# Two-layer token model with experts, attention, pooling and feed-forward blocks

A Trainium2 kernel in Tile, and a series of changes to it. Each change is traced through the code, then its result is given.

Activations stay in SBUF as `h`, with high and low F32R parts in `xH` and `xL`; `gemm` adds three matmuls per k-block in PSUM, where tag `mm` has four one-bank slots and `a2` two two-bank slots. Weights come by sync-queue DMA into raw tiles dealt by `raw_n` over two pools, and `split_w` cuts them on the scalar and vector engines. `moe` routes the first 256 tokens, runs overflow rounds in a `For_i` loop, then runs `experts` once more, while the generator `early_ffn` computes one feed-forward part for the other 256 tokens through `fill`. `run` then calls `ffn`, `mix` and `ffn` in each of two layers, advancing side generators between loads. Tile orders conflicting accesses and hands out slots at first write, per tag in code order.

## The inputs

The reference program's inputs, by name, type and shape:

~~~text
x: float32 [1, 256, 1024]
norm_mix_g: float32 [1, 1024]
w_in: float32 [1, 1024, 4608]
w_gate: float32 [1, 1024, 2048]
b_gate: float32 [1, 2048]
w_sb_out: float32 [1, 512, 1024]
w_ret_out: float32 [1, 1024, 1024]
ret_norm_g: float32 [1, 1024]
w_out: float32 [1, 1024, 1024]
norm_ffn_g: float32 [1, 1024]
w_group_router: float32 [1, 1024, 4]
b_group_router: float32 [1, 4]
w_expert_router: float32 [1, 1024, 16]
b_expert_router: float32 [1, 16]
w_exp_gate: float32 [1, 16, 1024, 512]
w_exp_up: float32 [1, 16, 1024, 512]
w_exp_down: float32 [1, 16, 512, 1024]
norm_final_g: float32 [1024]
c_2: float32 [1, 1024]
ctx_2: float32 [1, 256, 1024]
c_ctx_2: float32 [1024]
w_ada_2: float32 [2, 1024, 9216]
b_ada_2: float32 [2, 9216]
norm_g_2: float32 [2, 3, 1024]
ffn1_up_2: float32 [2, 1024, 5632]
ffn1_down_2: float32 [2, 2816, 1024]
ffn2_up_2: float32 [2, 1024, 5632]
ffn2_down_2: float32 [2, 2816, 1024]
w_in_2: float32 [2, 1024, 1792]
w_out_2: float32 [2, 1024, 1024]
na_rpb_2: float32 [2, 4, 15, 31]
pool_w_2: float32 [2, 4, 64, 64]
pool_scale_2: float32 [2, 256]
q_norm_g_2: float32 [2, 64]
k_norm_g_2: float32 [2, 64]
final_g_2: float32 [1024]
~~~

## The kernel

This version passes the check below. Parts that the changes do not touch are left out, as marked.

~~~python
from contextlib import ExitStack
import numpy as np
import concourse.bass as bass
import concourse.tile as tile
from concourse import mybir
F32 = mybir.dt.float32
F32R = mybir.dt.float32r
I32 = mybir.dt.int32
AF = mybir.ActivationFunctionType
ALU = mybir.AluOpType
AX = mybir.AxisListType
PSUM = bass.MemoryType.PSUM
D = 1024
KD = 8
S = 256
T2 = 512
EPS = 1e-6
NFF = 22
PARTS = (6, 6, 6, 4)
EARLY = 1
NEG = -1e30
_INS = [
# ... lines 23 to 28 left out
def shape_constants():
# ... lines 30 to 68 left out
    for h in range(8):
# ... lines 70 to 75 left out
        dec[:, h] = (0.125 * np.concatenate([blk, off], axis=1)).astype(f4)
    pc = np.zeros((128, 2, 256), f4)
    for j in range(2):
        for m in range(128):
            w = (2, 4, 8, 16)[j * 2 + m // 64]
            lo = np.clip(t - w // 2, 0, 256)
            hi = np.clip(t - w // 2 + w, 0, 256)
            pc[m, j] = (1.0 / (hi - lo)).astype(f4)
    qc = 63 - p % 64
    kc = np.arange(64)
# ... lines 86 to 91 left out
    rank4 = np.tile(np.array([4, 3, 2, 1], f4), (128, 1))
# ... lines 93 to 97 left out
    c["k_dec"] = dec.reshape(128, 8 * 256)
    c["k_pool"] = pc.reshape(128, 512)
    sel = np.zeros((128, 12), f4)
    for g in range(4):
# ... lines 102 to 105 left out
    slot = np.tile(np.arange(64, dtype=f4), (128, 1))
    c["k_small"] = np.concatenate([nam, bl2, rank4, slot, sel, unit], axis=1)
    return {k: np.ascontiguousarray(v, dtype=f4) for k, v in c.items()}
VECS = (("mix", 8), ("bg", 16), ("ret", 8), ("ffn", 8), ("fin1", 8), ("fin2", 8), ("ng", 48), ("c", 8),
        ("cc", 8), ("ps", 4), ("qn", 2), ("kn", 2))
VEC_SRC = {"mix": "norm_mix_g", "bg": "b_gate", "ret": "ret_norm_g", "ffn": "norm_ffn_g",
# ... lines 112 to 123 left out
def body(tc, I, out, probe=None):
    with ExitStack() as ctx:
        try:
            Builder(tc, I, out, ctx, probe).run()
        except Stop:
            pass
def weave(main, side, n):
    for _ in main:
        for _ in range(n):
            if next(side, None) is None:
                break
    for _ in side:
        pass
def blend(main, side, n):
    due = 0.0
    for _ in main:
        due += n
        while due >= 1.0:
            next(side, None)
            due -= 1.0
    for _ in side:
        pass
class Builder:
    def __init__(self, tc, I, out, ctx, probe):
        self.tc, self.I, self.out, self.ctx, self.probe = tc, I, out, ctx, probe
        self.nc = tc.nc
        self.const = self.pool("const", 1)
        self.raw = self.pool("raw", 3)
        self.scr = self.pool("scr", 7)
        self.ps = self.pool("ps", 1, space=PSUM)
        self.raw_more, self.raw_loop, self.raw_n = None, None, 0
        self.pending, self.early, self.norm_a2 = iter(()), iter(()), False
    def pool(self, name, bufs, **k):
        return self.ctx.enter_context(self.tc.tile_pool(name=name, bufs=bufs, **k))
    def sub(self, name, bufs):
        return self.tc.tile_pool(name=name, bufs=bufs, reuse_waits="tile")
    def mm(self, name="mm"):
        return self.ps.tile([128, 512], F32, tag="mm", name=name, bufs=4)
    def a2(self, name="a2"):
        return self.ps.tile([128, 2, 512], F32, tag="a2", name=name, bufs=2)
    def s512(self, name="sc"):
        return self.scr.tile([128, 512], F32, tag="s", name=name)
    def small(self, shape, name, dt=F32):
        return self.scr.tile(shape, dt, tag="sm_" + name, name=name, bufs=2)
    def dump(self, name, ap):
        if self.probe and name == self.probe[0]:
            self.nc.sync.dma_start(self.probe[1], ap)
            raise Stop
    def rawtile(self):
        p = self.raw
        if self.raw_loop is not None:
            p = self.raw_loop
        elif self.raw_more is not None:
            p = self.raw if self.raw_n % self.raws < 3 else self.raw_more
            self.raw_n += 1
        return p.tile([128, 2048], F32, tag="raw" if p is not self.wsp else "w", name="raw")
    def load(self, src, k, cols):
        v = self.rawtile()[:, :k * cols].rearrange("p (k c) -> p k c", c=cols)
        self.nc.sync.dma_start(v, src)
        return v
    def rows(self, w, r0, k, c0, cols):
        return self.load(w[r0:r0 + 128 * k, c0:c0 + cols].rearrange("(k p) c -> p k c", p=128), k, cols)
    def split_w(self, v):
        k, cols = v.shape[1], v.shape[2]
        r = lambda t: t[:, :k * cols].rearrange("p (k c) -> p k c", c=cols)
        w = self.wsp.tile([128, 2, 1024], F32R, tag="w", name="w")
        wh, wl = r(w[:, 0, :]), r(w[:, 1, :])
        self.nc.scalar.activation(wh, v, AF.Copy)
        self.nc.vector.tensor_tensor(wl, v, wh.bitcast(F32), ALU.subtract)
        return wh, wl
    def split_a(self, hi, lo, src):
        self.nc.scalar.activation(hi, src, AF.Copy)
        self.nc.vector.tensor_tensor(lo, src, hi.bitcast(F32), ALU.subtract)
    def gemm(self, o, w, act, after=lambda k: None, ks=None):
        wH, wL = w
        n = wH.shape[1]
        mm = self.nc.tensor.matmul
        for k in ks or range(n):
            aH, aL = act(k)
            mm(o, wH[:, k, :], aH, start=(k == 0), stop=False)
            mm(o, wH[:, k, :], aL, start=False, stop=False)
            mm(o, wL[:, k, :], aH, start=False, stop=(k == n - 1))
            after(k)
    def first(self, todo, vs):
        part = lambda v: slice(v * S, (v + 1) * S)
        for w, o in todo:
            self.gemm(o[:, part(vs[0])], w, self.xact(part(vs[0])), lambda k: k % 4 == 3 and self.advance())
        self.settle()
        for v in vs[1:]:
            sl = part(v)
            some = [(w, o[:, sl]) for w, o in todo if sl.stop <= o.shape[-1]]
# ... lines 215 to 219 left out
    def xact(self, sl):
        return lambda k: (self.xH[:, k, sl], self.xL[:, k, sl])
# ... lines 222 to 230 left out
    def rsqrt(self, v, n, name):
        V = self.nc.vector
# ... lines 233 to 243 left out
    def spread(self, r, name):
        n = r.shape[-1]
        rb = self.nps(name)
        for t in range(n):
            self.nc.tensor.transpose(rb[:, t * 128:(t + 1) * 128], r[:, t:t + 1].to_broadcast([128, 128]),
                                     self.ident)
        return rb[:, :n * 128]
    def rstd(self, sq):
        nc = self.nc
        ss = self.nps("ss")
        for t in range(2):
            parts = [(q, a) for q in sq for a in range(2)]
            for i, (q, a) in enumerate(parts):
                nc.tensor.matmul(ss[:, t:t + 1], q[:, a * S + t * 128:a * S + (t + 1) * 128], self.ones[:, 0:1],
                                 start=(i == 0), stop=(i == len(parts) - 1))
        m = self.small([128, 2], "nv")
        nc.vector.tensor_scalar(m, ss[:, :2], 1.0 / D, EPS, ALU.mult, ALU.add)
        return self.rsqrt(m, 2, "nr")
    def apply(self, v, rb, A, B, js=range(KD)):
        nc = self.nc
        sl = slice(v * S, (v + 1) * S)
        for j in js:
            t = self.s512("xt")[:, :S]
            nc.vector.scalar_tensor_tensor(t, self.h[:, j, sl], A(j), rb, ALU.mult, ALU.mult)
            hi, lo = self.xH[:, j, sl], self.xL[:, j, sl]
            if B is None:
                self.split_a(hi, lo, t)
            else:
                nc.scalar.activation(hi, t, AF.Identity, bias=B(j))
                nc.vector.scalar_tensor_tensor(lo, t, B(j), hi.bitcast(F32), ALU.add, ALU.subtract)
    def square(self, v, i, sq):
# ... lines 275 to 277 left out
        nc.scalar.activation(t.rearrange("p (j t) -> p j t", j=2), hs, AF.Square)
        if sq and i < 3:
            a = self.s512("sqa")
            nc.gpsimd.tensor_tensor(a, sq.pop(), t, ALU.add)
# ... lines 282 to 293 left out
    def nps(self, name):
        return self.a2(name)[:, 0, :] if self.norm_a2 else self.mm(name)
    def advance(self, n=1):
        for _ in range(n):
            if next(self.pending, None) is None:
                break
    def settle(self):
        for _ in self.pending:
            pass
    def setup(self):
        nc, I = self.nc, self.I
        C = self.const
        sqc = C.tile([128, 896], F32, name="sqc")
# ... lines 307 to 310 left out
        self.h = C.tile([128, KD, T2], F32, name="h")
        self.xH = C.tile([128, KD, T2], F32R, name="xH")
        self.xL = C.tile([128, KD, T2], F32R, name="xL")
# ... lines 314 to 321 left out
        k = C.tile([128, 209], F32, name="ksmall")
# ... lines 323 to 325 left out
        self.sT = C.tile([128, KD, 64], F32, name="sT")
        nc.vector.memset(self.sT, 0.0)
        self.wr = C.tile([128, KD, 20], F32, name="wr")
# ... lines 329 to 332 left out
        self.br = C.tile([128, 20], F32, name="br")
# ... lines 334 to 336 left out
        self.fin2 = C.tile([128, KD, 2], F32, name="fin2")
# ... lines 338 to 340 left out
        self.mods = C.tile([128, 2, 72, 2], F32, name="mods")
        self.amod = C.tile([128, 2, 3, KD, 2], F32, name="amod")
        self.gmod = C.tile([128, 2, 3, KD, 2], F32, name="gmod")
# ... lines 344 to 367 left out
    def token_tiles(self, src):
        xs = [[self.s512("xt") for q in range(2)] for t in range(2)]
        for t in range(2):
            for q in range(2):
                self.nc.sync.dma_start(xs[t][q], src[0, t * 128:(t + 1) * 128, q * 512:(q + 1) * 512])
        return xs
# ... lines 374 to 383 left out
    def vector_rows(self):
        nc, I = self.nc, self.I
        rows = self.s512("vrows")[:, :128]
        nc.scalar.dma_start(rows, I["vec_rows"])
        brow = self.s512("brow")[:72, :256].rearrange("p (l c) -> p l c", l=2)
        nc.scalar.dma_start(brow, I["b_ada_2"].rearrange("l (r c) -> r l c", c=128))
        return rows, brow
    def vectors(self, rows, brow):
# ... lines 392 to 396 left out
        self.vT = C.tile([128, 128], F32, name="vT")
# ... lines 398 to 400 left out
        self.bT = C.tile([128, 2, 72], F32, name="bT")
# ... lines 402 to 405 left out
    def vec(self, name, j, n=1):
        o = self.voff[name] + j
        return self.vT[:, o:o + n]
    def ada(self, l, n, on_vector):
        V, mm = self.nc.vector, self.nc.tensor.matmul
        ps = self.mm("ada_ps")
        late = []
        def flush(keep):
            while len(late) > keep:
                acc, u = late.pop(0)
                for v in range(2):
                    r = 2 * u + v
                    g = r % 4
                    mm(ps[g * 32:(g + 1) * 32, :], self.unit[:, 31 - r:63 - r], acc[v],
                       start=(u < 2), stop=(u > 3))
        for u in range(6):
            c = 6 * n + u
            if on_vector:
                acc = [self.acc.tile([128, 512], F32, tag=f"acc{v}", name=f"acc{v}") for v in range(2)]
            for kh in range(2):
                w = self.rows(self.I["w_ada_2"][l], kh * 512, 4, c * 512, 512)
                for g in range(4):
                    k = kh * 4 + g
                    if on_vector:
                        for v in range(2):
                            s = self.sT[:, k, 30 + v:31 + v]
                            if k == 0:
                                ins = V.tensor_scalar(acc[v], w[:, g, :], s, None, ALU.mult)
                            else:
                                ins = V.scalar_tensor_tensor(acc[v], w[:, g, :], s, acc[v], ALU.mult, ALU.add)
                            self.tc.keep_in_program_order(ins)
                        yield True
                    else:
                        mm(ps[g * 32:(g + 1) * 32, :], self.sT[:, k, 30 - 2 * u:62 - 2 * u], w[:, g, :],
                           start=(u == 0 and kh == 0), stop=(u == 5 and kh == 1))
                if not on_vector:
                    yield True
            if on_vector:
                late.append((acc, u))
                flush(1)
                yield True
        flush(0)
        yield True
        sb = self.s512("ada_s")
        V.tensor_copy(sb, ps)
        yield True
        pt = self.mm("ada_t")
        for q in range(4):
            mm(pt[:, q * 12:q * 12 + 12], sb[:, q * 128:(q + 1) * 128], self.sel, start=True, stop=True)
        for v in range(2):
            V.tensor_tensor(self.mods[:, l, n * 24:n * 24 + 24, v].rearrange("p (u q) -> p u q", q=4),
                            pt[:, :48].rearrange("p (q u v) -> p u q v", q=4, v=2)[:, :, :, v],
                            self.bT[:, l, n * 24:n * 24 + 24].rearrange("p (u q) -> p u q", q=4), ALU.add)
        for v in range(2):
            V.scalar_tensor_tensor(
                self.amod[:, l, n, :, v], self.mods[:, l, (3 * n + 1) * 8:(3 * n + 2) * 8, v], 1.0,
                self.vec("ng", (l * 3 + n) * 8, 8), ALU.add, ALU.mult)
        V.tensor_scalar(self.gmod[:, l, n], self.mods[:, l, (3 * n + 2) * 8:(3 * n + 3) * 8, :],
                        1.0 if n == 1 else 0.5, None, ALU.mult)
        yield True
    def adas(self, *lns):
        for l, n in lns:
            yield from self.ada(l, n, True)
    def ffn(self, l, n, up, dn, vs, side, pace, after):
        nc = self.nc
        self.raw_n, self.raws = 0, 7
        if len(vs) == 1:
            self.settle()
        N = 256 * len(vs)
        full = slice(0, N)
        half = lambda v: slice(v * S, (v + 1) * S)
        with self.sub("hid", 8) as hp, self.sub("rawf", 4) as self.raw_more, \
                self.sub("acc", 2) as self.acc:
            f0 = 0
            for pi, nf in enumerate(PARTS):
                hid = []
                full_n = 256 * len(vs)
                N = 256 if l + n == 0 and pi == EARLY else full_n
                full = slice(0, N)
                for c in range(nf // 2):
                    c0 = (f0 + 2 * c) * 128
                    va = self.rows(up, 0, KD, c0, 256)
                    vb = self.rows(up, 0, KD, NFF * 128 + c0, 256)
                    todo = []
                    for i in range(2):
                        cs = slice(i * 128, (i + 1) * 128)
                        p = self.a2("pab")
                        todo.append((self.split_w(va[:, :, cs]), p[:, 0, :]))
                        todo.append((self.split_w(vb[:, :, cs]), p[:, 1, :]))
                        if pi == 0 and c == 0 and i == 0 and len(vs) == 2:
                            continue
                        if len(todo) == 4:
                            self.first(todo, vs)
                        else:
                            for w, o in todo:
                                self.gemm(o[:, full], w, self.xact(full))
                        for z in range(0, len(todo), 2):
                            pa, pb = todo[z][1][:, full], todo[z + 1][1][:, full]
                            s = self.s512("fs")[:, full]
                            nc.scalar.activation(s, pa, AF.Silu)
                            t = self.s512("ft")[:, full]
                            nc.vector.tensor_tensor(t, s, pb, ALU.mult)
                            hH, hL = (hp.tile([128, 256 * len(vs)], F32R, tag=x, name=x)[:, full]
                                      for x in ("hH", "hL"))
                            self.split_a(hH, hL, t)
                            hid.append((hH, hL))
                        todo = []
                        for _ in range(pace[0] if N == full_n else 2):
                            next(side, None)
                if pi < len(PARTS) - 1:
                    for dc in range(4):
                        v = self.rows(dn, f0 * 128, nf, dc * 256, 256)
                        for i in range(2):
                            w = self.split_w(v[:, :, i * 128:(i + 1) * 128])
                            p = self.mm("pd")
                            self.gemm(p[:, full], w, lambda f: hid[f])
                            for v2 in range(N // S):
                                self.residual(p[:, half(v2)], 2 * dc + i, l, n, v2)
                        for _ in range(pace[1] if N == full_n else 1):
                            next(side, None)
                else:
                    for _ in side:
                        pass
                    ws = [self.split_w(self.rows(dn, f0 * 128, nf, dc * 256, 256)) for dc in range(4)]
                    for v in sorted(vs):
                        sq = []
                        for d in range(KD):
                            cs = slice(d % 2 * 128, d % 2 * 128 + 128)
                            w = [z[:, :, cs] for z in ws[d // 2]]
                            p = self.mm("pd")[:, :S]
# ... lines 536 to 540 left out
                        self.settle()
                        if after is not None:
                            self.pending = self.normed(*after, v, sq)
                        else:
                            self.sq = sq
                f0 += nf
            self.raw_more = None
    def residual(self, p, d, l, n, v):
        hs = self.h[:, d, v * S:(v + 1) * S]
        self.nc.vector.scalar_tensor_tensor(hs, p, self.gmod[:, l, n, d, v:v + 1], hs, ALU.mult, ALU.add)
    def to_tokens(self, src, dst, nt, ch0):
        nc = self.nc
        p = self.mm("tt")
        for t in range(nt):
            nc.tensor.transpose(p[:, t * 128:(t + 1) * 128], src[:, t * 128:(t + 1) * 128], self.ident)
        nc.scalar.activation(dst[:, 0:nt, ch0:ch0 + 128],
                             p[:, :128 * nt].rearrange("p (t c) -> p t c", c=128), AF.Copy)
    def block1(self):
        nc, I = self.nc, self.I
        w_in = I["w_in"][0]
        act = self.xact(slice(0, S))
        drain = lambda g: [None for _ in g]
        def chain(*gens):
            for g in gens:
                yield from g
        with self.sub("wsp1", 4) as self.wsp, self.sub("b1", 1) as P:
            dec = P.tile([128, 8, 256], F32, name="dec")
            nc.gpsimd.dma_start(dec, I["k_dec"].rearrange("p (h c) -> p h c", h=8))
            rot = P.tile([128, 512], F32, name="rot1")
            nc.gpsimd.dma_start(rot, I["k_rot"][:, :512])
            cos, sin = rot[:, :256], rot[:, 256:]
            ysH = P.tile([128, 4, S], F32R, name="ysH")
            ysL = P.tile([128, 4, S], F32R, name="ysL")
            rv = P.tile([128, 2, 1024], F32, name="rvt")
            rq = P.tile([128, 4, S], F32, name="rq")
            rk = P.tile([128, 4, S], F32, name="rk")
            rg = self.h[:, :, S:]
            yrH, yrL = self.xH[:, :, S:], self.xL[:, :, S:]
            def vcons(dst):
                def f(t, p):
                    s = self.s512("vs")[:, :S]
                    nc.vector.tensor_copy(s, p)
                    self.to_tokens(s, dst, 2, t * 128)
                return f
# ... lines 585 to 595 left out
            with self.sub("sb", 1) as Q, self.sub("sbw", 2) as W:
                sbc = Q.tile([128, 2, 384], F32, name="sbc")
# ... lines 598 to 600 left out
                q = Q.tile([128, 4, S], F32, name="sbq")
                kt = Q.tile([128, 4, S], F32, name="sbk")
                v = Q.tile([128, 2, 512], F32, name="sbv")
# ... lines 604 to 607 left out
                drain(self.proj(w_in, 0, KD, 1024, 4, act, S, vcons(v)))
                hs = [slice(0, 64), slice(64, 128)]
                def sb1(hp):
                    z = self.a2("sbz")
# ... lines 612 to 617 left out
                    zs = W.tile([128, 2, 384], F32, name="zs")
                    nc.vector.tensor_copy(zs, z[:, :, :384])
                    l = W.tile([128, 2, 384], F32, tag="lw", name="lk")
# ... lines 621 to 623 left out
                    sp = W.tile([128, 2, 384], F32, name="sp")
# ... lines 625 to 628 left out
                def sb2(zs, sp):
# ... lines 630 to 634 left out
                    wt = W.tile([128, 2, 384], F32, tag="lw", name="wt")
# ... lines 636 to 666 left out
                def both():
                    side = self.ada(0, 0, False)
                    for z in main:
                        next(side, None)
                        yield z
                    for _ in side:
                        yield True
                weave(both(), sb(), 1)
            with self.sub("rt", 1) as G, self.sub("rtw", 2) as W:
                gates = G.tile([128, 16, S], F32, name="gates")
                ys = G.tile([128, 8, S], F32, name="ys")
                hs = [slice(0, 64), slice(64, 128)]
                def ret():
                    ss = self.mm("yss")
                    prev = None
                    for hp in range(5):
                        st = None
                        if hp < 4:
# ... lines 685 to 691 left out
                            st = W.tile([128, 2, 384], F32, name="st")
# ... lines 693 to 695 left out
                            yield True
                        if prev is not None:
                            g = hp - 1
                            y = self.mm("ry")
                            for a in range(2):
                                vs = slice((2 * g + a) * 128, (2 * g + a + 1) * 128)
                                o = a * 256
                                nc.tensor.matmul(y[:, o:o + 256], rv[:, 0, vs], prev[:, a, :256],
                                                 start=True, stop=False)
                                nc.tensor.matmul(y[:, o + 128:o + 256], rv[:, 1, vs], prev[:, a, 256:384],
                                                 start=False, stop=True)
                            yv = ys[:, 2 * g:2 * g + 2, :]
# ... lines 708 to 739 left out
                def mcons(t, p):
                    s = self.s512("ms")[:, :S]
                    nc.vector.tensor_tensor(s, p, gates[:, 8 + t, :], ALU.mult)
                    nc.vector.tensor_tensor(s, gates[:, t, :], s, ALU.add)
                    self.split_a(mH[:, t, :], mL[:, t, :], s)
# ... lines 745 to 755 left out
                def logits(k):
                    for t in range(2):
                        nc.tensor.matmul(lg[:, t * 20:t * 20 + 20], self.h[:, k, t * 128:(t + 1) * 128],
                                         self.wr[:, k, :], start=(k + t == 0), stop=(k + t == KD))
                def hcons(t, p):
                    hs = self.h[:, t, :S]
                    nc.vector.tensor_tensor(hs, hs, p, ALU.add)
                    if t % 2:
                        self.square(0, t // 2, hsq)
                    if t > 1:
                        logits(t - 2)
# ... lines 767 to 773 left out
    def sbout(self, gates, act):
        nc = self.nc
        gv = gates.rearrange("p t s -> p (t s)")
        for i in range(4):
            nc.scalar.activation(gv[:, i * 1024:(i + 1) * 1024], gv[:, i * 1024:(i + 1) * 1024], AF.Sigmoid)
        yield from self.proj(self.I["w_sb_out"][0], 0, 4, 0, 8, act, S,
                             lambda t, p: nc.vector.tensor_tensor(gates[:, t, :], p, gates[:, t, :], ALU.mult))
    def moe(self):
        nc, I = self.nc, self.I
        V = nc.vector
        self.raw_n, self.raws = 0, 7
        with self.sub("hn", 1) as Q, self.sub("hide", PARTS[EARLY]) as E, self.sub("moe", 1) as P, \
                self.sub("wspe", 2) as self.wsp, self.sub("moew", 1) as W, self.sub("rawm", 4) as self.raw_more:
            hH = [Q.tile([128, 1024], F32R, name=f"hnH{t}") for t in range(2)]
            hL = [Q.tile([128, 1024], F32R, name=f"hnL{t}") for t in range(2)]
            rs = self.rs
            self.early = self.early_ffn(E)
            self.fill(3)
            comb, sel = self.route(self.lg, rs, P)
            self.fill(3)
            pp = self.mm("pos")
            nc.tensor.matmul(pp[:, 0:16], self.before, sel[:, 0, :], start=True, stop=True)
            nc.tensor.matmul(pp[:, 16:32], self.before, sel[:, 1, :], start=True, stop=False)
            nc.tensor.matmul(pp[:, 16:32], self.ones, sel[:, 0, :], start=False, stop=True)
            for t in range(2):
                nc.tensor.matmul(pp[:, 32:48], self.ones, sel[:, t, :], start=(t == 0), stop=(t == 1))
            mc = P.tile([128, 1], F32, name="mc")
            V.tensor_reduce(mc, pp[:, 32:48], AX.X, ALU.max)
            mi = P.tile([128, 1], I32, name="mi")
            V.tensor_scalar(mi, mc, -1.0, None, ALU.add)
            V.tensor_scalar(mi, mi, 6, None, ALU.logical_shift_right)
            pos = P.tile([128, 2, 16], F32, name="pos")
            V.scalar_tensor_tensor(pos, pp[:, :32].rearrange("p (t e) -> p t e", t=2), 1.0, sel,
                                   ALU.add, ALU.mult)
            V.tensor_scalar(pos, pos, -1.0, None, ALU.add)
            for t in range(2):
                for q in range(2):
                    p = self.a2("hnt")[:, 0, :] if q else self.mm("hnt")
                    for j in range(4):
                        nc.tensor.transpose(p[:, j * 128:(j + 1) * 128],
                                            self.h[:, q * 4 + j, t * 128:(t + 1) * 128], self.ident)
                    hi, lo = hH[t][:, q * 512:(q + 1) * 512], hL[t][:, q * 512:(q + 1) * 512]
                    nc.scalar.activation(hi, p, AF.Copy, scale=rs[:, t:t + 1])
                    V.scalar_tensor_tensor(lo, p, rs[:, t:t + 1], hi.bitcast(F32), ALU.mult, ALU.subtract)
            self.fill(10)
            self.gates_of_route()
            more = nc.values_load(mi[0:1, 0:1], min_val=0, max_val=3)
            order = [(p, c) for p in range(8) for c in range(12)]
            ready = {pc: self.expert_chunk(*pc) for pc in order[:5]}
            pos2 = P.tile([128, 2, 16], F32, name="pos2")
            V.tensor_copy(pos2, pos)
            self.raw_loop = self.wsp
            with self.tc.For_i(0, more, 1):
                V.tensor_scalar(pos2, pos2, -64.0, None, ALU.add)
                for _ in self.experts(pos2, comb, hH, hL, P, W, {}):
                    pass
            self.raw_loop = None
            for _ in self.experts(pos, comb, hH, hL, P, W, ready):
                pass
            for _ in self.early:
                pass
            self.raw_more = None
        self.pending = self.two_norms(self.sums)
    def fill(self, n):
        for _ in range(n):
            next(self.early, None)
    def early_ffn(self, E):
        nc, I = self.nc, self.I
        up, dn = I["ffn1_up_2"][0], I["ffn1_down_2"][0]
        f0, nf = sum(PARTS[:EARLY]), PARTS[EARLY]
        sl = slice(S, 2 * S)
        hid = []
        def fetch(c):
            c0 = (f0 + 2 * c) * 128
            return [self.rows(up, 0, KD, m + c0, 256) for m in (0, NFF * 128)]
        nxt = fetch(0)
        for c in range(nf // 2):
            cur, nxt = nxt, fetch(c + 1) if 2 * c + 2 < nf else None
            for i in range(2):
# ... lines 853 to 855 left out
                    for ks in (range(4), range(4, KD)):
                        self.gemm(p[:, m * S:(m + 1) * S], w, self.xact(sl), ks=ks)
                        if m == 0 or ks[0] == 0:
                            yield True
                s, t = self.s512("fs")[:, :S], self.s512("ft")[:, :S]
                nc.scalar.activation(s, p[:, :S], AF.Silu)
                nc.vector.tensor_tensor(t, s, p[:, S:], ALU.mult)
                hid.append([E.tile([128, S], F32R, tag=x, name=x) for x in ("eH", "eL")])
                self.split_a(*hid[-1], t)
                yield True
        for dc in range(4):
            v = self.rows(dn, f0 * 128, nf, dc * 256, 256)
            for i in range(2):
                w = self.split_w(v[:, :, i * 128:(i + 1) * 128])
                p = self.mm("pd")[:, :S]
                self.gemm(p, w, lambda f: hid[f])
                self.residual(p, 2 * dc + i, 0, 0, 1)
                yield True
    def expert_chunk(self, p, c):
        I = self.I
        e = 2 * p + c % 2
        if c < 8:
            return self.rows(I[("w_exp_gate", "w_exp_up")[c // 4]][0, e], c // 2 % 2 * 512, 4, 0, 512)
        return self.rows(I["w_exp_down"][0, e], (c - 8) // 2 * 256, 2, 0, 1024)
    def experts(self, pos, comb, hH, hL, P, W, ready):
        nc, I = self.nc, self.I
        V = nc.vector
        mm = nc.tensor.matmul
        G = self.xH[:, :, :S].rearrange("p (t k) s -> p t k s", t=2)
        GT = self.xL[:, :, :S]
        xg = {}
        def chunk(p, c):
            w = ready.pop((p, c), None)
            return w if w is not None else self.expert_chunk(p, c)
        def gather(n):
            for t in range(2):
# ... lines 892 to 895 left out
            xg[n] = P.tile([128, KD, 256], F32, tag="xg", name="xg", bufs=2)
            for k2 in range(KD // 2):
                p = self.mm("xgp")
                for i in range(2):
                    cs = slice((2 * k2 + i) * 128, (2 * k2 + i + 1) * 128)
                    o = p[:, i * 256:(i + 1) * 256]
                    mm(o, hH[0][:, cs], gs[0], start=True, stop=False)
                    mm(o, hL[0][:, cs], gs[0], start=False, stop=False)
                    mm(o, hH[1][:, cs], gs[1], start=False, stop=False)
                    mm(o, hL[1][:, cs], gs[1], start=False, stop=True)
                for i in range(2):
                    k = 2 * k2 + i
                    if i:
                        nc.scalar.activation(xg[n][:, k, :], p[:, i * 256:(i + 1) * 256], AF.Copy,
                                             scale=self.vec("ffn", k))
                    else:
                        V.tensor_scalar(xg[n][:, k, :], p[:, i * 256:(i + 1) * 256], self.vec("ffn", k), None,
                                        ALU.mult)
        gf = lambda t, p, a=0, n=128: G[:, t, p // 2, p % 2 * 128 + a:p % 2 * 128 + a + n].bitcast(F32)
        gs = P.tile([128, 8], F32, name="gs")
        def slot_gates(n):
# ... lines 917 to 928 left out
            nc.scalar.activation(GT[:, 2 * n:2 * n + 2, :], pt.rearrange("p (i s) -> p i s", i=2), AF.Copy)
        both = ((0,), (1,)) if self.raw_loop is not None else ((0, 1),)
        gather(0)
        for p in range(8):
            es = (2 * p, 2 * p + 1)
            pr = self.a2("egu")
            for m in range(2):
                for kh in range(2):
                    for aa in both:
                        w = {a: chunk(p, m * 4 + kh * 2 + a) for a in aa}
                        for kk in range(4):
                            for a in aa:
                                mm(pr[a * 64:a * 64 + 64, m, :],
                                   xg[p // 2][:, kh * 4 + kk, es[a] % 4 * 64:es[a] % 4 * 64 + 64], w[a][:, kk, :],
                                   start=(kh == 0 and kk == 0), stop=(kh == 1 and kk == 3))
                    if self.raw_loop is None:
                        self.fill(1)
            if p % 2 == 0:
                slot_gates(p // 2)
# ... lines 948 to 955 left out
            hT = W.tile([128, 4, 128], F32, name="hT", bufs=2)
            V.tensor_copy(hT, pt.rearrange("p (f s) -> p f s", f=4))
            y = self.a2("ey")
            for fh in range(2):
                for aa in both:
                    w = {a: chunk(p, 8 + fh * 2 + a) for a in aa}
                    for ff in range(2):
                        f = fh * 2 + ff
                        for n in range(2):
                            for a in aa:
                                mm(y[a * 64:a * 64 + 64, n, :], hT[:, f, a * 64:a * 64 + 64],
                                   w[a][:, ff, n * 512:(n + 1) * 512], start=(f == 0), stop=(f == 3))
                if self.raw_loop is None:
                    self.fill(1)
            yH = W.tile([128, 1024], F32R, name="yH")
            yL = W.tile([128, 1024], F32R, name="yL")
# ... lines 972 to 994 left out
    def two_norms(self, ss):
        V = self.nc.vector
# ... lines 997 to 1021 left out
    def route(self, lg, rs, P):
        nc = self.nc
        V = nc.vector
        A = lambda shape, name: P.tile(shape, F32, name="rt_" + name)
        L = A([128, 2, 20], "L")
# ... lines 1027 to 1056 left out
        def spread(dst, o):
            for t in range(2):
                V.tensor_tensor(dst[:, t].rearrange("p (g e) -> p g e", g=4),
                                og[:, t, :, None].to_broadcast([128, 4, 4]),
                                o[:, t, None, :].to_broadcast([128, 4, 4]), ALU.mult)
# ... lines 1062 to 1064 left out
    def gates_of_route(self):
        nc = self.nc
        V = nc.vector
        gl, gm, m1, m2, o1, o2, comb, spread, A = self.route_gates
        d = A([128, 2, 4], "d")
        V.tensor_tensor(d, gl, gm.to_broadcast([128, 2, 4]), ALU.subtract)
        e2 = A([128, 2, 1], "e2")
        V.tensor_tensor(e2, m2, m1, ALU.subtract)
        nc.scalar.activation(d, d, AF.Exp)
        nc.scalar.activation(e2, e2, AF.Exp)
        den = A([128, 2, 1], "den")
        V.tensor_reduce(den, d, AX.X, ALU.add)
        pg = A([128, 2, 1], "pg")
        V.reciprocal(pg, den)
        dn = A([128, 2, 1], "dn")
        V.tensor_scalar(dn, e2, 1.0, None, ALU.add)
        g1 = A([128, 2, 1], "g1")
        V.reciprocal(g1, dn)
        g2 = A([128, 2, 1], "g2")
        V.tensor_tensor(g2, e2, g1, ALU.mult)
        V.tensor_tensor(g1, g1, pg, ALU.mult)
        V.tensor_tensor(g2, g2, pg, ALU.mult)
        V.tensor_tensor(o1, o1, g1.to_broadcast([128, 2, 4]), ALU.mult)
        V.tensor_tensor(o2, o2, g2.to_broadcast([128, 2, 4]), ALU.mult)
        V.tensor_tensor(o1, o1, o2, ALU.add)
        spread(comb, o1)
    def mix(self, l):
# ... lines 1092 to 1094 left out
        NX = 512 if full else 256
        with self.sub("mx", 1) as P, self.sub("mxw", 2) as W:
            def width(ct):
                return 512 if (full or ct in (2, 3, 4, 5, 12, 13)) else 256
            def weights(c):
                v = self.rows(w_in, 0, KD, c * 256, 256)
                return [self.split_w(v[:, :, i * 128:(i + 1) * 128]) for i in range(2)]
# ... lines 1102 to 1105 left out
            rot = P.tile([128, 512], F32, name="rot2")
            nc.gpsimd.dma_start(rot, I["k_rot"][:, 512:])
            cos, sin = rot[:, :256], rot[:, 256:]
            pcn = P.tile([128, 2, 256], F32, name="pcn")
            nc.gpsimd.dma_start(pcn, I["k_pool"].rearrange("p (j t) -> p j t", j=2))
            bias = P.tile([128, 2, 4, 256], F32, name="bias")
# ... lines 1112 to 1122 left out
            pw = P.tile([128, 2, 128], F32, name="pw")
# ... lines 1124 to 1127 left out
            qa = P.tile([128, 2, 512], F32, name="qa")
            ka = P.tile([128, 2, 512], F32, name="ka")
            va = P.tile([128, 4, 256], F32, name="va")
            ub = P.tile([128, 2, 2, 272], F32, name="ub")
            nc.gpsimd.memset(ub, 0.0)
            qc = P.tile([128, 5, 512], F32, name="qc")
            k2 = P.tile([128, 2, 512], F32, name="k2")
            vc = P.tile([128, 4, 128], F32, name="vc")
            oF = P.tile([128, 4, 512], F32, name="oF")
            ss = self.a2("qss").rearrange("p a b -> p (a b)")
            g8 = P.tile([128, 1], F32, name="g8")
# ... lines 1139 to 1167 left out
            def rest():
                for c in (5, 3, 0, 1, 2):
# ... lines 1170 to 1178 left out
                    if c == 3:
                        pooled.extend(self.pool_sums(ub, pcn, NX))
            def side():
                yield from self.qk_norm(l, ss, qc, k2, g8, cos, sin, full, P)
                yield from self.attend(1, qc, k2, vc, None, oF, full, W)
            def w_out(k0, n, c0, cols):
                return self.split_w(self.rows(I["w_out_2"][l], k0 * 128, n, c0, cols))
# ... lines 1186 to 1222 left out
    def qk_norm(self, l, ss, qc, k2, g8, cos, sin, full, P):
        nc = self.nc
        NX = 512 if full else 256
        sv = ss[:, :40].rearrange("p (t c a) -> p t c a", t=5, a=2)
        v = P.tile([128, 5, 4, 2], F32, name="qv")
# ... lines 1228 to 1271 left out
    def attend(self, kind, q, k, v, bias, oF, full, W):
# ... lines 1273 to 1277 left out
        def keys(hp, a):
            return k[hs[a], hp, :] if kind == 0 else k[hs[a], (2 * hp + a) // 4, :]
        def scores(hp, qt):
# ... lines 1281 to 1302 left out
            mx = W.tile([128, 4], F32, name="mx", bufs=3)[:, :n]
            nc.vector.tensor_reduce(mx, s.rearrange("p a (m k) -> p (a m) k", m=m), AX.X, ALU.max, negate=True)
            e = W.tile([128, 2, 512], F32, name="e")
            sm = W.tile([128, 4], F32, name="sm", bufs=3)[:, :n]
# ... lines 1307 to 1311 left out
            rc = W.tile([128, 4], F32, name="rc", bufs=3)[:, :n]
            nc.vector.reciprocal(rc, sm)
            dg = W.tile([128, 4, 128], F32, name="dg")
# ... lines 1315 to 1317 left out
        def values(hp, qt, e, dg, m):
            if hp not in outs:
                outs[hp] = self.mm("ao")
            o = outs[hp]
            T = self.a2("aT")
# ... lines 1323 to 1326 left out
            pT = W.tile([128, 2, 4, 128], F32, name="pT")
# ... lines 1328 to 1335 left out
            else:
                for t in range(2):
                    for j in range(2):
                        for a in range(2):
                            mm(o[hs[a], 256 + t * 128:256 + (t + 1) * 128], v[:, 2 + j, vo[a]:vo[a] + 64],
                               pT[:, a, 2 * t + j, :], start=(j == 0), stop=(j == 1))
            if qt == (2 if full else 1):
                n = 512 if full else 256
                o = outs.pop(hp)[:, :n]
                if kind == 0:
# ... lines 1346 to 1349 left out
        for hp in range(nh // 2):
            for qt in range(3 if full else 2):
                st = scores(hp, qt)
                yield True
                if prev is not None:
                    values(*prev)
                    yield True
                prev = (hp, qt) + st
        values(*prev)
    def pool_sums(self, ub, pcn, NX):
        nc = self.nc
        G = nc.gpsimd
        m = NX // 256
        ys = []
        for j in range(2):
            y = self.s512("py")[:, :NX]
            for v in range(m):
# ... lines 1367 to 1371 left out
                G.tensor_tensor(w2[lo:, 2:270], w[lo:, 1:269], w[lo:, 3:271], ALU.add)
                srcs = ((slice(0, 64), w), (slice(64, 128), w2))
                if j == 1:
                    w3 = self.s512("plc")
                    G.tensor_tensor(w3[:, 4:268], w2[:, 2:266], w2[:, 6:270], ALU.add)
                    w4 = self.s512("pld")
                    G.tensor_tensor(w4[64:, 8:264], w3[64:, 4:260], w3[64:, 12:268], ALU.add)
                    srcs = ((slice(0, 64), w3), (slice(64, 128), w4))
                yv = y[:, v * 256:(v + 1) * 256]
                for sl, sw in srcs:
# ... lines 1382 to 1393 left out
    def finish(self):
        nc = self.nc
        r = self.rstd(self.sq)
        for q in range(2):
            for j in range(4):
                hs = self.h[:, q * 4 + j, :S]
                nc.vector.tensor_scalar(hs, hs, self.vec("fin2", q * 4 + j), None, ALU.mult)
            for t in range(2):
                p = self.mm("op")
                for j in range(4):
                    nc.tensor.transpose(p[:, j * 128:(j + 1) * 128],
                                        self.h[:, q * 4 + j, t * 128:(t + 1) * 128], self.ident)
                o = self.s512("ot")
                nc.scalar.activation(o, p, AF.Copy, scale=r[:, t:t + 1])
                nc.sync.dma_start(self.out[0, t * 128:(t + 1) * 128, q * 512:(q + 1) * 512], o)
    def run(self):
        I = self.I
        self.setup()
        self.block1()
        self.moe()
        self.wsp = self.pool("wsp", 4, reuse_waits="tile")
        for l in range(2):
            side = self.adas((0, 1), (0, 2)) if l == 0 else self.adas((1, 2))
            self.ffn(l, 0, I["ffn1_up_2"][l], I["ffn1_down_2"][l], (1, 0) if l == 0 else (0, 1), side, (5, 3),
                     (l, 1))
            self.dump(f"f1_{l}", self.h)
            self.mix(l)
            side = self.adas((1, 0), (1, 1)) if l == 0 else iter(())
            self.ffn(l, 2, I["ffn2_up_2"][l], I["ffn2_down_2"][l], (0, 1) if l == 0 else (0,), side, (5, 3),
                     (1, 0) if l == 0 else None)
            self.dump(f"f2_{l}", self.h)
        self.finish()
def host_arrays(inputs):
    arrays = {}
    arrays["x"] = np.ascontiguousarray(inputs["x"])
    arrays["vec_rows"] = vec_rows(inputs)
    for name in _INS:
        if name != "x" and name not in VEC_SRC.values():
            arrays[name] = np.ascontiguousarray(inputs[name])
    arrays.update(shape_constants())
    return arrays
def kernel(**inputs):
    import concourse.bacc as bacc
    from concourse.bass_utils import run_bass_kernel_spmd
    nc = bacc.Bacc("TRN2", target_bir_lowering=False, num_devices=1)
    arrays = host_arrays(inputs)
    I = {}
    for name, a in arrays.items():
        I[name] = nc.dram_tensor(name, a.shape, mybir.dt.from_np(a.dtype), kind="ExternalInput").ap()
    out = nc.dram_tensor("y_out", (1, 256, 1024), F32, kind="ExternalOutput").ap()
    with tile.TileContext(nc) as tc:
        body(tc, I, out)
    r = run_bass_kernel_spmd(nc, [arrays], core_ids=[0])
    return r.results[0]["y_out"]
~~~

## The check

Each version is built for the chip and then run in the instruction-level simulator with its race detector on. The run must end, and the outputs must be finite and agree with the reference within bounds. A version can fail by a data race (a PSUM bank conflict among them), a semaphore race, a deadlock, NaN or inf, wrong values, a read of memory that it has not written, or a refusal by the build. The simulator fills memory that was never written with NaN and refuses most reads of bytes that still belong to an earlier tile. Tile gives a tile its slot at its first write; tiles of one tag take their slots in the order in which the code first writes them, while other ready work may be reordered; a deadlock over slots is found when the kernel is built.

## Change 1, to the kernel above

~~~diff
--- before.py
+++ after.py
@@ -176,7 +176,7 @@
         elif self.raw_more is not None:
             p = self.raw if self.raw_n % self.raws < 3 else self.raw_more
             self.raw_n += 1
-        return p.tile([128, 2048], F32, tag="raw" if p is not self.wsp else "w", name="raw")
+        return p.tile([128, 2048], F32, tag="raw", name="raw")
     def load(self, src, k, cols):
         v = self.rawtile()[:, :k * cols].rearrange("p (k c) -> p k c", c=cols)
         self.nc.sync.dma_start(v, src)
@@ -186,8 +186,8 @@
     def split_w(self, v):
         k, cols = v.shape[1], v.shape[2]
         r = lambda t: t[:, :k * cols].rearrange("p (k c) -> p k c", c=cols)
-        w = self.wsp.tile([128, 2, 1024], F32R, tag="w", name="w")
-        wh, wl = r(w[:, 0, :]), r(w[:, 1, :])
+        wh = r(self.wsp.tile([128, 1024], F32R, tag="wh", name="wh"))
+        wl = r(self.wsp.tile([128, 1024], F32R, tag="wl", name="wl"))
         self.nc.scalar.activation(wh, v, AF.Copy)
         self.nc.vector.tensor_tensor(wl, v, wh.bitcast(F32), ALU.subtract)
         return wh, wl
@@ -479,8 +479,7 @@
             f0 = 0
             for pi, nf in enumerate(PARTS):
                 hid = []
-                full_n = 256 * len(vs)
-                N = 256 if l + n == 0 and pi == EARLY else full_n
+                N = 256 if l + n == 0 and pi == EARLY else 256 * len(vs)
                 full = slice(0, N)
                 for c in range(nf // 2):
                     c0 = (f0 + 2 * c) * 128
@@ -510,7 +509,7 @@
                             self.split_a(hH, hL, t)
                             hid.append((hH, hL))
                         todo = []
-                        for _ in range(pace[0] if N == full_n else 2):
+                        for _ in range(pace):
                             next(side, None)
                 if pi < len(PARTS) - 1:
                     for dc in range(4):
@@ -521,7 +520,7 @@
                             self.gemm(p[:, full], w, lambda f: hid[f])
                             for v2 in range(N // S):
                                 self.residual(p[:, half(v2)], 2 * dc + i, l, n, v2)
-                        for _ in range(pace[1] if N == full_n else 1):
+                        for _ in range(pace // 2):
                             next(side, None)
                 else:
                     for _ in side:
@@ -781,9 +780,9 @@
     def moe(self):
         nc, I = self.nc, self.I
         V = nc.vector
-        self.raw_n, self.raws = 0, 7
-        with self.sub("hn", 1) as Q, self.sub("hide", PARTS[EARLY]) as E, self.sub("moe", 1) as P, \
-                self.sub("wspe", 2) as self.wsp, self.sub("moew", 1) as W, self.sub("rawm", 4) as self.raw_more:
+        self.raw_n, self.raws = 0, 6
+        with self.sub("wspe", 2) as self.wsp, self.sub("hide", PARTS[EARLY]) as E, self.sub("hn", 1) as Q, \
+                self.sub("moe", 1) as P, self.sub("moew", 1) as W, self.sub("rawm", 3) as self.raw_more:
             hH = [Q.tile([128, 1024], F32R, name=f"hnH{t}") for t in range(2)]
             hL = [Q.tile([128, 1024], F32R, name=f"hnL{t}") for t in range(2)]
             rs = self.rs
@@ -815,15 +814,14 @@
                     hi, lo = hH[t][:, q * 512:(q + 1) * 512], hL[t][:, q * 512:(q + 1) * 512]
                     nc.scalar.activation(hi, p, AF.Copy, scale=rs[:, t:t + 1])
                     V.scalar_tensor_tensor(lo, p, rs[:, t:t + 1], hi.bitcast(F32), ALU.mult, ALU.subtract)
-            self.fill(10)
+            self.fill(2)
             self.gates_of_route()
             more = nc.values_load(mi[0:1, 0:1], min_val=0, max_val=3)
             order = [(p, c) for p in range(8) for c in range(12)]
-            ready = {pc: self.expert_chunk(*pc) for pc in order[:5]}
+            ready = {pc: self.expert_chunk(*pc) for pc in order[:4]}
             pos2 = P.tile([128, 2, 16], F32, name="pos2")
             V.tensor_copy(pos2, pos)
-            self.raw_loop = self.wsp
-            with self.tc.For_i(0, more, 1):
+            with self.sub("rawo", 1) as self.raw_loop, self.tc.For_i(0, more, 1):
                 V.tensor_scalar(pos2, pos2, -64.0, None, ALU.add)
                 for _ in self.experts(pos2, comb, hH, hL, P, W, {}):
                     pass
@@ -1414,12 +1412,12 @@
         self.wsp = self.pool("wsp", 4, reuse_waits="tile")
         for l in range(2):
             side = self.adas((0, 1), (0, 2)) if l == 0 else self.adas((1, 2))
-            self.ffn(l, 0, I["ffn1_up_2"][l], I["ffn1_down_2"][l], (1, 0) if l == 0 else (0, 1), side, (5, 3),
+            self.ffn(l, 0, I["ffn1_up_2"][l], I["ffn1_down_2"][l], (1, 0) if l == 0 else (0, 1), side, 5,
                      (l, 1))
             self.dump(f"f1_{l}", self.h)
             self.mix(l)
             side = self.adas((1, 0), (1, 1)) if l == 0 else iter(())
-            self.ffn(l, 2, I["ffn2_up_2"][l], I["ffn2_down_2"][l], (0, 1) if l == 0 else (0,), side, (5, 3),
+            self.ffn(l, 2, I["ffn2_up_2"][l], I["ffn2_down_2"][l], (0, 1) if l == 0 else (0,), side, 5,
                      (1, 0) if l == 0 else None)
             self.dump(f"f2_{l}", self.h)
         self.finish()
~~~

The change splits `w` into `wh` and `wl`, moves loop loads to a one-buffer `rawo`, sets `rawm` to three buffers with a cycle of six, preloads four chunks, fills twice before `gates_of_route`, and uses one `pace`. Two things are to be checked: whether six raw slots hold the `nxt` and `ready` tiles live across the loop, and whether one `rawo` slot serves each chunk in `experts`.

`early_ffn` takes four steps per `i`, the fourth after `split_a`. `fill(3)`, `fill(3)` and `fill(2)` make eight, exactly `c = 0`, so no `p` is open and the loop's `xgp` tiles find all of tag `mm`. By `raw_n`, loads 0 and 1 are fully split. Load 2 stays in `raw` and 3 in `rawm`; `ready` puts 4 and 5 in `rawm`, and 6 and 7 in the slots of 0 and 1. That is three and three. After the loop `fetch(2)` takes loads 8 and 9, one per pool, so once `c = 1` is split two slots per pool remain for each chunk pair. The splits of `c = 1` wait for gemms into its first `p`, which the code writes ahead of pair 0's results, and each later `dc` load is a single tile.

Inside the loop `both` is `((0,), (1,))`, so `w` holds one chunk, and all its matmuls precede the next `chunk` call. `ready` is `{}` and `fill` is skipped, so one `rawo` slot serves. The two values of `a` write partitions 0–63 and 64–127; the Trainium skill's PSUM page limits a start flag's clearing to the quadrants written. `rawo` costs the 8 KiB per partition that `rawm` gave up. In `ffn`, `pace` changes how far `side` gets before the last part drains it.

Verdict: it passes the check.

Result: the version passed the check.

## Change 2, on top of change 1

~~~diff
--- before.py
+++ after.py
@@ -504,8 +504,8 @@
                             nc.scalar.activation(s, pa, AF.Silu)
                             t = self.s512("ft")[:, full]
                             nc.vector.tensor_tensor(t, s, pb, ALU.mult)
-                            hH, hL = (hp.tile([128, 256 * len(vs)], F32R, tag=x, name=x)[:, full]
-                                      for x in ("hH", "hL"))
+                            hH = hp.tile([128, N], F32R, tag="hH", name="hH")
+                            hL = hp.tile([128, N], F32R, tag="hL", name="hL")
                             self.split_a(hH, hL, t)
                             hid.append((hH, hL))
                         todo = []
~~~

The change allocates `hH` and `hL` in `ffn` as separate tiles `N` columns wide, in place of full-width tiles sliced to `full`. Two things are to be checked: whether the slots of tags `hH` and `hL` fit the widest tile when widths differ between parts, and whether every later read through `hid` stays within the `N` columns written for that part.

Pool `hid` is opened once per `ffn` call with `bufs` 8, and Tile sizes a tag's slots to the widest tile of that tag. `N` is `256 * len(vs)` in every part except `pi == EARLY` of the call with `l + n == 0`, where it is 256 beside 512. A 256-column tile fits in a 2 KiB slot. A part keeps at most six tiles of each tag alive, so eight slots are enough.

`s` and `t` are cut to `full`, so `split_a` writes all `N` columns of `hH` and `hL`. For parts before the last, `lambda f: hid[f]` hands these tiles to `gemm`, which writes `p[:, full]`, also `N` columns. `residual` then runs for `range(N // S)`, one half in the narrow part and never beyond the columns written.

`hid = []` starts each part afresh, so the narrow tiles never reach the last part. There `N` is `256 * len(vs)`, which spans every half named in `vs`; the single-half call passes `(0,)`. Each column read through `hid` was written for that part.

Verdict: it passes the check.

Result: the version passed the check.

## Change 3, on top of change 2

~~~diff
--- before.py
+++ after.py
@@ -479,8 +479,6 @@
             f0 = 0
             for pi, nf in enumerate(PARTS):
                 hid = []
-                N = 256 if l + n == 0 and pi == EARLY else 256 * len(vs)
-                full = slice(0, N)
                 for c in range(nf // 2):
                     c0 = (f0 + 2 * c) * 128
                     va = self.rows(up, 0, KD, c0, 256)
~~~

The change deletes the per-part assignment of `N` and `full` in `ffn`, so every part uses the values set at the top of the function. Two things are to be checked: whether each part's contribution reaches each half of `h` exactly once, counting what `early_ffn` adds through `residual`, and whether the `hH` and `hL` tiles are written over all the columns that the down `gemm` reads.

`early_ffn` takes `f0, nf = sum(PARTS[:EARLY]), PARTS[EARLY]`, that is hidden blocks 6 to 11 of `ffn1_up_2[0]` and `ffn1_down_2[0]`, on columns `slice(S, 2 * S)`. It ends in `self.residual(p, 2 * dc + i, 0, 0, 1)`, which adds the product to half 1 of `h`. `moe` drains the generator, and `run` calls `moe` before `ffn`. In the call with `l = 0`, `n = 0`, part `pi = 1` also has `f0 = 6`, `nf = 6` and the same two weight arrays. `N` is now 512 there, so `range(N // S)` gives `v2` 0 and 1, and half 1 receives blocks 6 to 11 a second time. Half 0 receives them once.

`hH` and `hL` are 512 columns wide, `split_a` fills all of them, and `gemm` reads `full`, the same 512, so no unwritten column is read.

`finish` stores only half 0, but half 1 feeds it. In `mix`, `width` keeps 512 columns for tiles 2 to 5, 12 and 13 even when `NX` is 256, and `run` still passes `(0, 1)` to layer 1's first `ffn`, so the work kept for half 0 also uses half 1. The doubled term therefore reaches the stored output.

Verdict: it gives wrong values.

Result: the version gave wrong values.

~~~text
output 0 (1, 256, 1024): relative error 1.494e-01 (under 2e-2 is asked for); farthest at (0, 27, 798): -0.5424954891204834 for 1.1563568115234375
~~~
